# A change to a kernel

A Trainium2 kernel in raw Bass. Each change is traced through the code before it is run; then its result is given, and at the end why.

## The inputs

From the reference program:

~~~python
D_MODEL = 1024
BATCH = 1
SEQ = 256
DEPTH = 2
DEC_BATCH = 1
DEC_SEQ = 256
PAST_LEN = 128
GRID_W = 64
N_MIXERS = 2
N_RWKV = (DEPTH + 1) // 2
N_ATTN = DEPTH // 2
RW_HEAD = 64
RW_HEADS = D_MODEL // RW_HEAD
LORA_W = 64
LORA_A = 64
LORA_V = 32
LORA_G = 128
GN_EPS = 64e-5
AT_HEAD = 128
AT_QH = D_MODEL // AT_HEAD
AT_KVH = 2
AT_GROUP = AT_QH // AT_KVH
Q_BLOCK = 128
ROPE_THETA = 10000.0
D_FF = 2816
NORM_EPS = 1e-6
F32 = jnp.float32
kernel_name = 'hybrid_rwkv7_axial_gqa_encoder'
_drawn_inputs = setup_inputs
def setup_inputs(seed: int = 0) -> dict:
    key = jax.random.key(seed)
    ks = iter(jax.random.split(key, 48))
    D, F, H, N = D_MODEL, D_FF, RW_HEADS, RW_HEAD
    NR, NA = N_RWKV, N_ATTN
    def nrm(shape, scale):
        return jax.random.normal(next(ks), shape, F32) * scale
    def uni(shape, lo, hi):
        return jax.random.uniform(next(ks), shape, F32, lo, hi)
    qkv_w = (AT_QH + 2 * AT_KVH) * AT_HEAD
    return {
        'x_prompt': nrm((BATCH, SEQ, D), 1.0),
        'x_sample': nrm((DEC_BATCH, DEC_SEQ, D), 1.0),
        'c_prompt': nrm((BATCH, D), 1.0),
        'c_sample': nrm((DEC_BATCH, D), 1.0),
        'ada_w': nrm((DEPTH, D, 6 * D), 0.5 * D ** -0.5),
        'ada_b': nrm((DEPTH, 6 * D), 0.02),
        'norm_g': 1.0 + nrm((DEPTH, 4, D), 0.02),
        'rw_mu': uni((NR, 6, D), 0.0, 1.0),
        'rw_rkv': nrm((NR, 3, D, D), D ** -0.5),
        'rw_w0': uni((NR, 2, D), -6.0, -1.0),
        'rw_wA': nrm((NR, 2, D, LORA_W), D ** -0.5),
        'rw_wB': nrm((NR, 2, LORA_W, D), 0.1 * LORA_W ** -0.5),
        'rw_a0': nrm((NR, 2, D), 0.1),
        'rw_aA': nrm((NR, 2, D, LORA_A), D ** -0.5),
        'rw_aB': nrm((NR, 2, LORA_A, D), 0.1 * LORA_A ** -0.5),
        'rw_gA': nrm((NR, D, LORA_G), D ** -0.5),
        'rw_gB': nrm((NR, LORA_G, D), LORA_G ** -0.5),
        'rw_kk': 0.85 + nrm((NR, D), 0.02),
        'rw_ka': 1.0 + nrm((NR, D), 0.02),
        'rw_rk': nrm((NR, H, N), 0.1),
        'rw_lnx': jnp.stack([1.0 + nrm((NR, D), 0.02), nrm((NR, D), 0.02)], axis=1),
        'rw_o': nrm((NR, D, D), D ** -0.5),
        'rw_v0': nrm((NR - 1, D), 0.1),
        'rw_vA': nrm((NR - 1, D, LORA_V), D ** -0.5),
        'rw_vB': nrm((NR - 1, LORA_V, D), LORA_V ** -0.5),
        'at_qkv': nrm((NA, D, qkv_w), D ** -0.5),
        'at_qk_g': 1.0 + nrm((NA, 2, AT_HEAD), 0.02),
        'at_o': nrm((NA, D, D), D ** -0.5),
        'ffn_up': nrm((DEPTH, D, 2 * F), D ** -0.5),
        'ffn_conv_w': nrm((DEPTH, 3, F), 3 ** -0.5),
        'ffn_conv_b': nrm((DEPTH, F), 0.02),
        'ffn_down': nrm((DEPTH, F, D), F ** -0.5),
    }
def setup_inputs(seed=0):
    import zlib
    import numpy as np
    out = dict(_drawn_inputs(seed))
    spreads = {}
    factors = {'norm_g': 2.855,
     'rw_wA': 38.657,
     'rw_wB': 37.186,
     'rw_a0': 4.645,
     'rw_aA': 4.864,
     'rw_aB': 4.948,
     'rw_kk': 38.84,
     'rw_ka': 4.883,
     'at_qk_g': 8.0,
     'ffn_conv_b': 7.969}
    for name, (base, spread) in spreads.items():
        noise = np.random.default_rng([zlib.crc32(name.encode()), seed]).standard_normal(out[name].shape)
        drawn = base * np.exp(spread * noise) if base else spread * noise
        out[name] = __import__('jax').numpy.asarray(drawn.astype(out[name].dtype))
    for name, factor in factors.items():
        out[name] = (out[name] * factor).astype(out[name].dtype)
    return out
~~~

## The kernel

This version passes the check below. Parts that the changes do not touch are left out, as marked.

~~~python
from contextlib import ExitStack
import numpy as np
import concourse.bass as bass
from concourse import mybir
F32 = mybir.dt.float32
F32R = mybir.dt.float32r
ALU = mybir.AluOpType
ACT = mybir.ActivationFunctionType
AX_X = mybir.AxisListType.X
P = 128
D = 1024
KT = D // P
NSEQ = 2
SEQ = 256
TOK = NSEQ * SEQ
# ... lines 16 to 19 left out
NDIR = 2
C = 64
NCH = TOK // C
CPS = SEQ // C
LEVELS = 5
# ... lines 25 to 35 left out
C_QKG = C_PAIR + KT * NPP
# ... lines 37 to 39 left out
K_BLK = K_ONES + P
K_ID = K_BLK + P
K_GM = K_ID + P
K_NT = K_GM + NDIR * P
K_M1 = K_NT + NDIR * C
K_LV = K_M1 + NDIR * C
K_RES = K_LV + NDIR * LEVELS * C
K_COS = K_RES + TOK
# ... lines 48 to 54 stand in the diff
    t = np.zeros((P, NCONST), np.float32)
    t[:, K_ONES:K_ONES + P] = 1.0 / D
    head = np.arange(P) // HEAD
    t[:, K_BLK:K_BLK + P] = (head[:, None] == head[None, :]) / HEAD
    t[:, K_ID:K_ID + P] = np.eye(P)
    i = np.arange(C)
    for n in range(NDIR):
        before = (i[:, None] < i[None, :]) if n == 0 else (i[:, None] > i[None, :])
        upto = before | (i[:, None] == i[None, :])
        gm = np.concatenate([before, upto], 1)
        t[:, K_GM + n * P:K_GM + (n + 1) * P] = np.concatenate([gm, gm], 0)
        t[:, K_NT + n * C:K_NT + (n + 1) * C] = np.tile(before.T, (2, 1))
        same = lambda b: (i[:, None] // b) == (i[None, :] // b)
        t[:, K_M1 + n * C:K_M1 + (n + 1) * C] = np.tile((before.T & same(2)) | np.eye(C, dtype=bool), (2, 1))
        for l in range(LEVELS):
            b = 2 ** (l + 1)
            m = (before & same(2 * b) & ~same(b)) | np.eye(C, dtype=bool)
            o = K_LV + (n * LEVELS + l) * C
            t[:, o:o + C] = np.tile(m, (2, 1))
    t[:, K_RES:K_RES + TOK] = (np.arange(TOK) % C != 0)
    tok = np.arange(SEQ)
    npair = AH // 4
    inv = ROPE_THETA ** (-np.arange(npair, dtype=np.float32) / npair)
    ang = np.concatenate([(tok // GRID_W)[:, None] * inv, (tok % GRID_W)[:, None] * inv], -1).astype(np.float32)
    t[:, K_COS:K_COS + SEQ] = np.tile(np.cos(ang).T, (2, 1))
    t[:, K_SIN:K_SIN + SEQ] = np.concatenate([np.sin(ang).T, -np.sin(ang).T], 0)
    t[:, K_EPS] = NORM_EPS
# ... lines 82 to 87 stand in the diff
    ctx = ExitStack()
    ADA = 3
# ... lines 90 to 93 left out
    with ctx:
        sb = lambda name, shape: ctx.enter_context(nc.sbuf_tensor(name, shape, F32))
        sem = lambda name: ctx.enter_context(nc.semaphore(name))
        x_res = sb("x_res", [P, KT, TOK])
        pt = sb("pt", [P, NPARAM])
        ct = sb("ct", [P, NCONST])
# ... lines 100 to 105 left out
        sx = sb("sx", [P, 2, NDIR, NSEQ, P])
# ... lines 107 to 140 left out
        ps = ctx.enter_context(nc.psum_tensor("ps", [P, 8, 512], F32))
        xr, xk, xv = (big[:, n * KT * TOK:(n + 1) * KT * TOK].rearrange("p (k t) -> p k t", k=KT) for n in range(3))
        mix_out = xr
        h_in = h_pad[:, :, :, 1:SEQ + 1]
        off = [0]
# ... lines 146 to 168 stand in the diff
        t_a1, t_b1, s_exc, s_inc, t_bonn, t_bon = (tile(ring[:, 1, :], n) for n in range(6))
        kbn = xt[:, 0:2048].rearrange("p (n c s) -> p n c s", n=NDIR, c=NCH)
        arn = xt[:, 2048:4096].rearrange("p (n c s) -> p n c s", n=NDIR, c=NCH)
# ... lines 172 to 175 left out
        sq2 = (gm_flat[:, 0:TOK], gm_flat[:, TOK:2 * TOK])
        NTMP = 4
# ... lines 178 to 184 stand in the diff
        att_hi = ff_hi[:, 0:KT, :]
        FU = NSEQ * (SEQ + 2)
# ... lines 187 to 189 left out
        out_sum = sx[:, 0, :, :, :].rearrange("p n q i -> p (n q i)")
# ... lines 191 to 209 left out
        ident = ct[:, K_ID:K_ID + P]
# ... lines 211 to 217 left out
        chunks = lambda ap: ap.rearrange("p (c t) -> p c t", c=NCH)
        pc = lambda n: pcur[:, n:n + 1]
        halves = ((0, C), (C, P))
# ... lines 221 to 226 left out
        pe_tick, act_tick, dve_tick, pool_tick = sem("pe_tick"), sem("act_tick"), sem("dve_tick"), sem("pool_tick")
# ... lines 228 to 254 left out
        sys, sys_in, gram, gram_in = sem("sys"), sem("sys_in"), sem("gram"), sem("gram_in")
        tr, tr_in, ident_in = sem("tr"), sem("tr_in"), sem("ident_in")
        xmm, xev, mmm, mev = (pair_of(n) for n in ("xmm", "xev", "mmm", "mev"))
        tmm, tev, fmm, fev = (pair_of(n) for n in ("tmm", "tev", "fmm", "fev"))
        x0_mm, x0_ev, u_mm, u_ev = (pair_of(n) for n in ("x0_mm", "x0_ev", "u_mm", "u_ev"))
        s_mm, s_ev = pair_of("s_mm"), pair_of("s_ev")
        y_mm, y_cp, y_in = sem("y_mm"), sem("y_cp"), sem("y_in")
# ... lines 262 to 278 left out
            def wait(self, n=None):
                if self.n:
                    self.eng.wait_ge(self.own, self.n if n is None else n)
# ... lines 282 to 377 left out
        def _(pe):
            mm, tp = nc.tensor.matmul, nc.tensor.transpose
# ... lines 380 to 485 left out
            def pair(p, before, after):
                a, b = p + 1, p - 1
                w = ring[:, 0, :]
                def next_keys(k):
                    if k == 0:
                        pe.wait_ge(pair_in, 16 * a + 16)
                        later(bon_in, 2 * a)
                    last = mm(ps[:, 7, :], w[:, D + k * P:D + (k + 1) * P], xk[:, k], start=(k == 0), stop=(k == KT - 1))
                    if k == KT - 1:
                        last.then_inc(projected, 1)
                def next_key_squares():
                    pe.wait_ge(evac, 8 * a + 2)
                    mm(ps[:, 7, :], blk, t_sq, start=True, stop=True).then_inc(head_sum, 1)
                def next_lora(f, n):
                    lo, hi = halves[n]
# ... lines 501 to 531 left out
                def next_bonus():
                    pe.wait_ge(evac, 8 * a + 7)
                    pe.wait_ge(bon_in, 2 * a + 1)
                    mm(ps[:, 7, :], blk, t_sq, start=True, stop=True).then_inc(head_sum, 1)
                def group_norm(step):
                    if step == 0:
                        later(norm_root, p + 1)
                        mm(ps[:, 6, :], blk, o_res[:, b, :], start=True, stop=True).then_inc(mean_mm, 1)
                    elif step == 1:
                        pe.wait_ge(dev_sq, b + 1)
                        mm(ps[:, 6, :], blk, c_sq, start=True, stop=True).then_inc(var_mm, 1)
                    else:
                        if after:
                            pe.wait_ge(evac, 8 * a + 4)
# ... lines 546 to 553 stand in the diff
                        for lo, hi in halves:
# ... lines 555 to 610 stand in the diff
                        next_inputs(l)
                    if l == 2 and before:
                        group_norm(2)
                    for n in range(NDIR):
# ... lines 615 to 683 stand in the diff
            def first_inputs():
                w = ring[:, 0, :]
                pe.wait_ge(pair_in, 16)
                def wide(bank, n, src):
                    return product(ps[:, bank, :], w[:, n * D:(n + 1) * D], src)
                def second(bank, f, n):
                    lo, hi = halves[n]
                    mm(ps[:, bank, :], w[lo:hi, (24 + f) * P:(25 + f) * P], lora[lo:hi, f, :],
# ... lines 692 to 697 left out
                mm(ps[:, 6, :], blk, t_sq, start=True, stop=True).then_inc(head_sum, 1)
# ... lines 699 to 702 left out
                mm(ps[:, 7, :], blk, t_sq, start=True, stop=True).then_inc(head_sum, 1)
# ... lines 704 to 709 left out
            mm(ps[:, 6, :], blk, o_res[:, KT - 1, :], start=True, stop=True).then_inc(mean_mm, 1)
            pe.wait_ge(dev_sq, KT)
            mm(ps[:, 2, :], blk, c_sq, start=True, stop=True).then_inc(var_mm, 1)
            pe.wait_ge(gated, KT - 1)
            pe.wait_ge(gate_in, 16 * KT)
            mm(ps[:, 7, :], gbt[:], lora[:, 2, :], start=True, stop=True).then_inc(gate_mm, 1)
# ... lines 716 to 721 left out
            pe.sem_inc(a_pv, 1)
            for m, bank in enumerate((0, 1, 6, 7)):
                piece(w.n + m, m % 2, ps[:, bank, :], att_hi, h_lo, KT, fresh=(m == 0))
                if m >= KVH:
                    pe.wait_ge(a_ev, m - KVH + 1)
                    mm(ps[:, 2 + m - KVH, :], ones, asq[m - KVH], start=True, stop=True).then_inc(a_ss, 1)
# ... lines 728 to 735 left out
            def query_squares(h, s):
                pe.wait_ge(a_ev, KVH + h + 1)
                pe.wait_ge(a_rt, h + KVH - 1)
                mm(ps[:, 2 + s, :], ones, asq[s], start=True, stop=True).then_inc(a_ss, 1)
# ... lines 740 to 789 left out
        def _(act):
            A = nc.scalar.activation
            norms = [0]
            gq, gk = pt[:, C_QKG:C_QKG + 1], pt[:, C_QKG + 1:C_QKG + 2]
# ... lines 794 to 844 left out
            def mlp(l, last_mlp):
                def late_columns(i, s):
                    m = TOK // P
                    act.wait_ge(late_cols[s], i + 1)
                    A(mod[:, bass.ds(m * (ADA_COLS + s) + 2 * m * i, m), :],
                      ps[:, 6 + s, 0:2 * m].rearrange("p (m q) -> p m q", m=m), ACT.Copy).then_inc(late_taken[s], 1)
                def up_round(i, cols, late=False):
                    for s in range(2):
# ... lines 853 to 864 left out
                        for x in range(2):
                            if late and s == 0:
                                act.wait_ge(late_done[x], i + 1)
                                A(late_rows[x], ps[:, 6 + x, :], ACT.Copy).then_inc(late_row[x], 1)
                            elif late:
                                late_columns(i, x)
                def down_round(i, ahead):
                    for s in range(2):
                        for h in range(2):
                            n = w.n + NRAW * i + 2 * s + h
                            used(n)
                            if h == 1:
                                output_squares(2 * i + s, s, ps[:, 4 + s, :])
                                A(o_res[:, bass.ds(2 * i + s, 1), :], ps[:, 4 + s:5 + s, :], ACT.Copy).then_inc(copied, 1)
# ... lines 879 to 894 left out
            def ada(i):
                def columns_out(n):
                    act.wait_ge(ada_cols, ADA * i + n + 1)
                    m = TOK // P
                    A(mod[:, bass.ds(ADA * m * i + m * n, m), :], ps[:, 4 + n, 0:2 * m].rearrange("p (m q) -> p m q", m=m),
                      ACT.Copy).then_inc(ada_taken, 1)
                for n in range(ADA):
                    act.wait_ge(ada_done[n], i + 1)
                    A(ada_rows[n], ps[:, n, :], ACT.Copy).then_inc(ada_row, 1)
# ... lines 904 to 915 left out
            A(lora[:, 0, :], ps[:, 1, :], ACT.Tanh)
# ... lines 917 to 923 stand in the diff
                    act.wait_ge(projected, 6 * a + count)
                    A(dst, ps[:, bank, :], ACT.Sigmoid, bias=pc(col)).then_inc(evac, 1)
                if step == 0:
# ... lines 927 to 930 left out
                    A(t_k, ps[:, bk, :], ACT.Copy).then_inc(evac, 1)
# ... lines 932 to 941 left out
                elif step == 5:
                    act.wait_ge(projected, 6 * a + 5)
                    A(t_r, ps[:, br, :], ACT.Copy).then_inc(evac, 1)
                    sigmoid(6, s_w[1], bw1, 1)
                elif step == 6:
                    act.wait_ge(pair_used, a + 1)
                    A(t_v, ps[:, bv, :], ACT.Copy).then_inc(evac, 1)
                else:
# ... lines 950 to 953 left out
                    act.wait_ge(expd, 6 * a + 3 * n + 2)
# ... lines 955 to 966 stand in the diff
                    A(c_sq, o_res[:, b, :], ACT.Square).then_inc(dev_sq, 1)
# ... lines 968 to 981 stand in the diff
                    if after:
# ... lines 983 to 999 stand in the diff
                        next_inputs(a, 6)
                    if after and j == 3:
                        next_inputs(a, 8)
                act.wait_ge(y_mm, 2 * CPS * (p + 1))
                act.sem_inc(act_tick, 1)
                A(o_res[:, p, :], ps[:, 0, :], ACT.Copy).then_inc(y_cp, 1)
# ... lines 1006 to 1015 left out
            A(c_b_last, ps[:, 2, :], ACT.Sqrt, bias=ct[:, K_EPS + 1:K_EPS + 2]).then_inc(var_root, 1)
# ... lines 1017 to 1031 left out
            for g in range(KVH):
                used(w.n + KVH + g)
                high(w.n + 2 * KVH + g, g, w.slot[g] + 1)
                A(qh[g], ps[:, 6 + g, :], ACT.Copy).then_inc(v_tr, 1)
            w.add(2 * KVH)
            def root_of(n, s):
                act.wait_ge(a_ss, n + 1)
                act.wait_ge(a_q, n - 1)
                A(ars[s], ps[:, 2 + s, :], ACT.Sqrt, scale=float(D // AH), bias=ct[:, K_EPS:K_EPS + 1]).then_inc(a_rt, 1)
# ... lines 1041 to 1046 left out
            for x in range(KVH):
                act.wait_ge(a_ss, x + 1)
                A(ars[x], ps[:, 2 + x, :], ACT.Sqrt, scale=float(D // AH), bias=ct[:, K_EPS:K_EPS + 1]).then_inc(a_rt, 1)
            for s in range(2):
                query(s, s, 1)
                act.wait_ge(a_tr, s + 1)
                A(vh[:, s, :, :], ps[:, 4 + s, :].rearrange("p (b d) -> p b d", b=4), ACT.Copy).then_inc(v_in, 1)
# ... lines 1054 to 1090 left out
        def _(dve):
# ... lines 1092 to 1192 left out
            for s in range(2):
                dve.sem_inc(taken[s], 1)
            dve.sem_inc(copied, NRAW)
            dve.sem_inc(ada_taken, ADA)
            for s in range(2):
                dve.sem_inc(late_taken[s], 1)
            dve.sem_inc(out_sq_added, 2)
            dve.sem_inc(a_o, 2)
# ... lines 1201 to 1211 left out
            for k in range(KT):
# ... lines 1213 to 1218 left out
                for n, dst in ((0, xr), (2, xk), (3, xv)):
                    own(V.scalar_tensor_tensor(seqs(dst[:, k, :]), seqs(x_res[:, k, :]), mu(n, k), h_in[:, k],
# ... lines 1221 to 1228 left out
                                           ALU.add).then_inc(mixed, 1)
                    n_ring += 1
# ... lines 1231 to 1237 stand in the diff
                V.tensor_copy(pcur[:, NPP:NPP + 2], derived[:, bass.ds(a, 1), :].squeeze(1)).then_inc(pcols, 1)
                dve.wait_ge(pcols, a + 1)
# ... lines 1240 to 1258 left out
            def bonus(a, step):
# ... lines 1260 to 1263 left out
                else:
# ... lines 1265 to 1268 left out
                    V.scalar_tensor_tensor(t_bonn, ps[:, 7, :], float(HEAD), t_v, ALU.mult, ALU.mult).then_inc(bon_in, 1)
# ... lines 1270 to 1285 left out
            def last_products(a):
# ... lines 1287 to 1289 left out
                V.tensor_tensor(arn[:, 1, :, C:P], chunks(t_r), chunks(s_inc), ALU.mult).then_inc(prep, 1)
            def centre(b, bank):
                dve.wait_ge(mean_mm, b + 1)
                V.tensor_tensor(o_res[:, b, :], o_res[:, b, :], ps[:, bank, :], ALU.subtract).then_inc(centred, 1)
# ... lines 1294 to 1311 left out
            def pair(p, before, after):
                a, b = p + 1, p - 1
# ... lines 1314 to 1329 stand in the diff
                    pair_columns(a)
                for l in range(LEVELS):
                    for n in range(NDIR):
                        dve.wait_ge(xmm[n], LEVELS * p + l + 1)
# ... lines 1334 to 1343 stand in the diff
                        finish(b, 1)
# ... lines 1345 to 1347 left out
                        rates(a)
# ... lines 1349 to 1376 stand in the diff
                        elif j == 1:
# ... lines 1378 to 1386 left out
            dve.sem_inc(gate_mm, 1)
# ... lines 1388 to 1424 left out
            def normalise(x, dst, n):
# ... lines 1426 to 1428 left out
                V.tensor_tensor(dst, rot[x], ars[x], ALU.mult).then_inc(a_q, 1)
# ... lines 1430 to 1475 left out
        def _(pool):
            own = Own(pool, pool_own)
            G = nc.gpsimd
# ... lines 1479 to 1484 left out
            def high_input(hi):
                for k in range(0, KT, 2):
                    pool.wait_ge(scaled_used, norms[0] * KT + k + 1)
                    G.tensor_copy(seqs(hi[:, k, :]), h_in[:, k]).then_inc(h_high, 1)
# ... lines 1489 to 1511 left out
            def post_norm(src):
# ... lines 1513 to 1515 left out
                for k in range(KT):
# ... lines 1517 to 1520 left out
                    G.tensor_tensor(tmp4[k % NTMP], src[:, k, :], rs, ALU.mult).then_inc(out_scaled, 1)
                norms[0] += 1
            G.memset(sx[:], 0.0)
            G.memset(h_pad[:, :, :, 0:1], 0.0)
# ... lines 1525 to 1533 stand in the diff
                own.wait()
                own(G.tensor_tensor(t_a[1], t_a[1], t_k, ALU.mult))
                own.wait()
                G.tensor_tensor(t_sq, t_a[0], t_a[1], ALU.add).then_inc(kd_sum, 1)
                pool.wait_ge(kd_sum, a + 1)
                pool.wait_ge(scanned, a + 1)
                G.tensor_tensor(s_exc, s_inc, s_w[0], ALU.subtract).then_inc(cum, 1)
                pool.wait_ge(cum, 2 * a + 1)
            def products(a, n):
# ... lines 1543 to 1545 left out
                own(G.tensor_tensor(kbn[:, n, :, 0:C], chunks(t_a[n]), chunks(s_e2), ALU.mult))
# ... lines 1547 to 1553 left out
            def carry(p, first=False):
# ... lines 1555 to 1557 left out
                pool.sem_inc(pool_tick, 1)
                own(G.tensor_copy(pend[:], pendn[:]))
                own.wait()
                G.tensor_copy(ar, arn).then_inc(carried, 1)
            def keep_bonus(p):
                pool.wait_ge(bon_in, 2 * p + 2)
                pool.sem_inc(pool_tick, 1)
                G.tensor_copy(t_bon, t_bonn).then_inc(bon_copied, 1)
            def pair(p, before, after):
                a = p + 1
                carry(p, not before)
# ... lines 1569 to 1581 stand in the diff
                keep_bonus(p)
                pool.wait_ge(bon_copied, p + 1)
                if after:
                    next_keys(a)
                    products(a, 0)
                    products(a, 1)
            next_keys(0)
# ... lines 1589 to 1673 left out
~~~

## The check

Each version is built for the chip and then run in the instruction-level simulator with its race detector on. The run must end, and the outputs must be finite and agree with the reference within bounds. A version can fail by a data race, a semaphore race, a deadlock, NaN or inf, wrong values, a read of memory that it has not written, or a refusal by the build. The simulator fills memory that was never written with NaN and refuses most reads of bytes that still belong to an earlier tile.

## Change 1, to the kernel above

~~~diff
--- before.py
+++ after.py
@@ -48,7 +48,8 @@
 K_SIN = K_COS + SEQ
 K_EPS = K_SIN + SEQ
 K_SEL = K_EPS + 2
-NCONST = K_SEL + NSEQ
+K_EYE = K_SEL + NSEQ
+NCONST = K_EYE + C
 CG = 32
 NCG = P // CG
 def constants():
@@ -82,6 +83,7 @@
     t[:, K_EPS + 1] = GN_EPS
     for q in range(NSEQ):
         t[q::CG, K_SEL + q] = 1.0
+    t[:, K_EYE:K_EYE + C] = np.tile(np.eye(C), (2, 1))
     return t
 def encoder_trunk(nc, xT, cT, params, consts, ada_w, lora_a, pair_w, gate_w, rw_o, at_kv, at_q, at_o,
                   ffn_up, ffn_down, yT):
@@ -146,23 +148,26 @@
         def part(n):
             off[0] += n
             return scan[:, off[0] - n:off[0]]
-        kb = part(2048).rearrange("p (n c s) -> p n c s", n=NDIR, c=NCH)
+        kb_flat = part(2048)
+        kb = kb_flat.rearrange("p (n f c s) -> p n f c s", n=NDIR, f=2, c=NCH)
         ar = part(2048).rearrange("p (n c s) -> p n c s", n=NDIR, c=NCH)
         gm_flat = part(4096)
-        gm = gm_flat.rearrange("p (n h c s) -> p n h c s", n=NDIR, h=2, c=NCH)
-        wv = part(1024).rearrange("p (c i) -> p c i", c=NCH)
-        nt = part(2048).rearrange("p (n c s) -> p n c s", n=NDIR, c=NCH)
-        mt = part(2048).rearrange("p (n c s) -> p n c s", n=NDIR, c=NCH)
+        gk = gm_flat[:, 0:2048].rearrange("p (n c s) -> p n c s", n=NDIR, c=NCH)
+        gb = gm_flat[:, 2048:3072].rearrange("p (n c s) -> p n c s", n=NDIR, c=NCH)
+        vt = gm_flat[:, 3072:3584].rearrange("p (c i) -> p c i", c=NCH)
+        ut = part(1024).rearrange("p (n c i) -> p n c i", n=NDIR, c=NCH)
+        nt = part(2048)[:, 0:1024].rearrange("p (n c s) -> p n c s", n=NDIR, c=NCH)
+        mt = part(2048)[:, 0:1024].rearrange("p (n c s) -> p n c s", n=NDIR, c=NCH)
         mc_flat = part(1024)
         mc = mc_flat.rearrange("p (n c s) -> p n c s", n=NDIR, c=NCH)
         xc_flat = part(1024)
         xc = xc_flat.rearrange("p (n c s) -> p n c s", n=NDIR, c=NCH)
-        x0s = xc_flat[0:C, 0:2 * NSEQ * P].rearrange("p (n q i) -> p n q i", n=NDIR, q=NSEQ)
+        x0s = xc_flat[:, 0:2 * NSEQ * C].rearrange("p (n q i) -> p n q i", n=NDIR, q=NSEQ)
         stmp = mc_flat[:, 0:2 * NSEQ * C].rearrange("p (n q i) -> p n q i", n=NDIR, q=NSEQ)
         ht = h_pad[:, :, :, :].rearrange("p k q t -> p (k q t)")
         xt = x_res[:, :, :].rearrange("p k t -> p (k t)")
         tile = lambda area, n: area[:, n * TOK:(n + 1) * TOK]
-        mf = ht[0:C, 0:4 * TOK].rearrange("p (n c h t) -> p n c h t", n=NDIR, c=NCH, h=2)
+        mf = ht[:, 0:2 * TOK].rearrange("p (n c t) -> p n c t", n=NDIR, c=NCH)
         c_sq, c_b = tile(ht, 0), tile(ht, 1)
         c_b_last = tile(xt, 0)
         t_r, t_v, t_nkk, s_e2 = (tile(ht, n) for n in range(4, 8))
@@ -178,7 +183,7 @@
         tmp4 = tuple(gm_flat[:, n * TOK:(n + 1) * TOK] for n in (2, 3, 5, 7))
         rs = gm_flat[:, 4 * TOK:5 * TOK]
         hsum = gm_flat[:, 6 * TOK:7 * TOK]
-        mixb = kb.rearrange("p n c s -> p (n c s)")
+        mixb = kb_flat
         mix4 = tuple(mixb[:, n * TOK:(n + 1) * TOK] for n in range(4))
         arf = ar.rearrange("p n c s -> p (n c s)")
         h_lo = h_lo_pad[:, :, :, 1:SEQ + 1]
@@ -546,8 +551,6 @@
                         pe.wait_ge(gate_in, 16 * b + 16)
                         mm(ps[:, 7, :], gbt[:], lora[:, 2, :], start=True, stop=True).then_inc(gate_mm, 1)
                 pe.wait_ge(prep, 2 * p + 2)
-                if before:
-                    pe.wait_ge(s_ev[0], (CPS - 1) * p)
                 pe.sem_inc(pe_tick, 1)
                 for n in range(NDIR):
                     for c in range(NCH):
@@ -555,56 +558,59 @@
                             last = mm(ps[lo:hi, 2 + n, c * C:(c + 1) * C], arn[lo:hi, n, c, 0:C], kbn[lo:hi, n, c, C:P],
                                       start=True, stop=True)
                     last.then_inc(sys, 1)
-                for g in range(8):
-                    n, h, q = g // 4, (g // 2) % 2, g % 2
+                for g in range(6):
                     bank = (4, 5, 0, 1)[g % 4]
                     if g == 2 and before:
                         pe.wait_ge(y_in, b + 1)
                     if g >= 4:
-                        pe.wait_ge(gram_in, 8 * p + g - 3)
-                    lo, hi = halves[h]
-                    for c in range(4):
-                        last = mm(ps[:, bank, c * P:(c + 1) * P], kbn[lo:hi, n, 4 * q + c, :], arn[lo:hi, n, 4 * q + c, :],
-                                  start=True, stop=True)
+                        pe.wait_ge(gram_in, 6 * p + g - 3)
+                    pe.sem_inc(pe_tick, 1)
+                    for c in range(NCH if g >= 4 else 4):
+                        for lo, hi in halves:
+                            if g < 4:
+                                n, cc = g // 2, 4 * (g % 2) + c
+                                last = mm(ps[lo:hi, bank, c * P:(c + 1) * P], kbn[lo:hi, n, cc, 0:C], arn[lo:hi, n, cc, :],
+                                          start=True, stop=True)
+                            else:
+                                n = g - 4
+                                last = mm(ps[lo:hi, bank, c * C:(c + 1) * C], kbn[lo:hi, n, c, C:P], arn[lo:hi, n, c, C:P],
+                                          start=True, stop=True)
                     last.then_inc(gram, 1)
                     if after:
-                        next_keys(g)
+                        for k in ((0,), (1,), (2,), (3,), (4, 5), (6, 7))[g]:
+                            next_keys(k)
                 if before:
                     group_norm(0)
-                for g in range(6):
-                    bank = (4, 5, 0, 1)[g % 4]
+                for g in range(5):
+                    bank = (0, 1, 4, 5)[g % 4]
                     if g < 4:
-                        pe.wait_ge(gram_in, 8 * p + 5 + g)
+                        pe.wait_ge(gram_in, 6 * p + 3 + g)
                     else:
-                        pe.wait_ge(tr_in, 6 * p + g - 3)
-                        pe.sem_inc(pe_tick, 1)
-                    for c in range(4):
-                        if g < 4:
-                            last = tp(ps[:, bank, c * P:(c + 1) * P], kbn[:, g // 2, 4 * (g % 2) + c, :], ident)
-                        else:
-                            cc = 4 * (g - 4) + c
-                            last = tp(ps[0:C, bank, c * P:(c + 1) * P], t_v[:, cc * C:(cc + 1) * C], ident)
+                        pe.wait_ge(tr_in, 5 * p + 1)
+                    pe.sem_inc(pe_tick, 1)
+                    for c in range(NCH):
+                        for lo, hi in halves:
+                            src = kbn[lo:hi, g // 2, c, (g % 2) * C:(g % 2 + 1) * C] if g < 4 else t_v[lo:hi, c * C:(c + 1) * C]
+                            last = mm(ps[lo:hi, bank, c * C:(c + 1) * C], src, ident[lo:hi, lo:hi], start=True, stop=True)
                     last.then_inc(tr, 1)
-                pe.wait_ge(tr_in, 6 * p + 6)
                 for n in range(NDIR):
                     pe.wait_ge(ident_in, 2 * p + n + 1)
+                    pe.sem_inc(pe_tick, 1)
                     for c in range(NCH):
-                        last = tp(ps[:, 2 * n + c // 4, (c % 4) * P:(c % 4 + 1) * P], mt[:, n, c, :], ident)
-                    last.then_inc(tmm[n], 1)
+                        for lo, hi in halves:
+                            last = mm(ps[lo:hi, 2 + n, c * C:(c + 1) * C], mt[lo:hi, n, c, :], ident[lo:hi, lo:hi],
+                                      start=True, stop=True)
+                    last.then_inc(mmm[n], 1)
+                pe.wait_ge(tr_in, 5 * p + 5)
                 for l in range(LEVELS):
                     for n in range(NDIR):
                         pe.wait_ge(mev[n], LEVELS * p + l + 1)
                         pe.sem_inc(pe_tick, 1)
                         for c in range(NCH):
                             for lo, hi in halves:
-                                last = mm(ps[lo:hi, 4 + n, c * C:(c + 1) * C], nt[lo:hi, n, c, lo:hi], mc[lo:hi, n, c, :],
+                                last = mm(ps[lo:hi, 4 + n, c * C:(c + 1) * C], nt[lo:hi, n, c, :], mc[lo:hi, n, c, :],
                                           start=True, stop=True)
                         last.then_inc(xmm[n], 1)
-                    if l > 0:
-                        for n in range(NDIR):
-                            for c in range(NCH):
-                                last = tp(ps[0:C, 2 * n + c // 4, (c % 4) * P:(c % 4 + 1) * P], mc[:, n, c, :], ident)
-                            last.then_inc(tmm[n], 1)
                     if l == 1 and before:
                         group_norm(1)
                     if after:
@@ -615,69 +621,105 @@
                         if l > 0:
                             pe.wait_ge(tev[n], (LEVELS - 1) * p + l)
                         pe.wait_ge(xev[n], LEVELS * p + l + 1)
+                        pe.sem_inc(pe_tick, 1)
+                        for c in range(NCH):
+                            for lo, hi in halves:
+                                last = mm(ps[lo:hi, 4 + n, c * C:(c + 1) * C], mt[lo:hi, n, c, :], xc[lo:hi, n, c, :],
+                                          start=True, stop=True)
+                        last.then_inc(mmm[n] if l < LEVELS - 1 else fmm[n], 1)
                         if l < LEVELS - 1:
-                            pe.sem_inc(pe_tick, 1)
                             for c in range(NCH):
                                 for lo, hi in halves:
-                                    last = mm(ps[lo:hi, 4 + n, c * C:(c + 1) * C], mt[lo:hi, n, c, lo:hi],
-                                              xc[lo:hi, n, c, :], start=True, stop=True)
-                            last.then_inc(mmm[n], 1)
-                        else:
-                            pe.sem_inc(pe_tick, 1)
-                            for c in range(NCH):
-                                for h, (lo, hi) in enumerate(halves):
-                                    last = mm(ps[0:C, 2 * n + h, c * C:(c + 1) * C], mt[lo:hi, n, c, lo:hi], xc[lo:hi, n, c, :],
+                                    last = mm(ps[lo:hi, 2 + n, c * C:(c + 1) * C], xc[lo:hi, n, c, :], mt[lo:hi, n, c, :],
                                               start=True, stop=True)
-                            last.then_inc(fmm[n], 1)
+                            last.then_inc(tmm[n], 1)
+                chunk = lambda n, q, j: q * CPS + (j if n == 0 else CPS - 1 - j)
+                state = lambda n, q, j, lo, hi: sx[lo:hi, j % 2, n, q, 0:C]
+                def from_values(n, j):
+                    for q in range(NSEQ):
+                        c = chunk(n, q, j)
+                        for lo, hi in halves:
+                            last = mm(ps[lo:hi, 2 + n, q * C:(q + 1) * C], gk[lo:hi, n, c, 0:C], vt[lo:hi, c, :],
+                                      start=(q == 0), stop=(j == 0), skip_group_check=True)
+                    if j == 0:
+                        last.then_inc(x0_mm[n], 1)
+                def from_state(n, j):
+                    for q in range(NSEQ):
+                        for lo, hi in halves:
+                            last = mm(ps[lo:hi, 2 + n, q * C:(q + 1) * C], ar[lo:hi, n, chunk(n, q, j), 0:C],
+                                      state(n, q, j, lo, hi), start=False, stop=True, skip_group_check=True)
+                    last.then_inc(x0_mm[n], 1)
+                def solved(n, j):
+                    pe.wait_ge(x0_ev[n], CPS * p + j + 1)
+                    pe.sem_inc(pe_tick, 1)
+                    for q in range(NSEQ):
+                        for lo, hi in halves:
+                            last = mm(ps[lo:hi, 4 + n, q * C:(q + 1) * C], mf[lo:hi, n, chunk(n, q, j), :],
+                                      x0s[lo:hi, n, q, :], start=True, stop=True)
+                    last.then_inc(u_mm[n], 1)
+                def state_keys(n, j):
+                    for q in range(NSEQ):
+                        c = chunk(n, q, j)
+                        for lo, hi in halves:
+                            mm(ps[lo:hi, 4 + n, 256 + q * C:256 + (q + 1) * C], kb[lo:hi, n, 0, c, :], vt[lo:hi, c, :],
+                               start=(q == 0), stop=False, skip_group_check=True)
+                def state_solved(n, j):
+                    for q in range(NSEQ):
+                        c = chunk(n, q, j)
+                        for lo, hi in halves:
+                            last = mm(ps[lo:hi, 4 + n, 256 + q * C:256 + (q + 1) * C], kb[lo:hi, n, 1, c, :],
+                                      ut[lo:hi, n, c, :], start=False, stop=True, skip_group_check=True)
+                    last.then_inc(s_mm[n], 1)
+                def output_known(n, j):
+                    for q in range(NSEQ):
+                        c = chunk(n, q, j)
+                        o = slice(c * C, (c + 1) * C)
+                        for lo, hi in halves:
+                            if j > 0:
+                                mm(ps[lo:hi, n, o], state(n, q, j, lo, hi), ar[lo:hi, n, c, C:P], start=(q == 0), stop=False,
+                                   skip_group_check=True)
+                            mm(ps[lo:hi, n, o], vt[lo:hi, c, :], gk[lo:hi, n, c, C:P], start=(j == 0 and q == 0), stop=False,
+                               skip_group_check=True)
+                def output_solved(n, j):
+                    for q in range(NSEQ):
+                        c = chunk(n, q, j)
+                        for lo, hi in halves:
+                            last = mm(ps[lo:hi, n, c * C:(c + 1) * C], ut[lo:hi, n, c, :], gb[lo:hi, n, c, :], start=False,
+                                      stop=True, skip_group_check=True)
+                    last.then_inc(y_mm, 1)
                 pe.wait_ge(carried, p + 1)
+                pe.sem_inc(pe_tick, 1)
                 for j in range(CPS):
-                    cs = [[q * CPS + (j if n == 0 else CPS - 1 - j) for q in range(NSEQ)] for n in range(NDIR)]
-                    st = sx[:, j % 2]
                     for n in range(NDIR):
                         if j == 0:
-                            pe.wait_ge(fev[n], p + 1)
+                            from_values(n, j)
                         else:
                             pe.wait_ge(s_ev[n], (CPS - 1) * p + j)
-                        pe.sem_inc(pe_tick, 1)
-                        for q in range(NSEQ):
-                            c, o = cs[n][q], q * P
-                            if j > 0:
-                                mm(ps[0:C, 4 + n, o:o + P], ar[:, n, c, 0:C], st[:, n, q, :], start=True, stop=False)
-                            for h in range(2):
-                                last = mm(ps[0:C, 4 + n, o + h * C:o + (h + 1) * C], gm[0:C, n, h, c, 0:C],
-                                          wv[0:C, c, h * C:(h + 1) * C], start=(j == 0), stop=(j == 0 or h == 1))
-                        last.then_inc(x0_mm[n], 1)
+                            pe.sem_inc(pe_tick, 1)
+                            from_state(n, j)
                     if j == 0 and after:
                         next_wide(2, xv, range(4, 8))
                     for n in range(NDIR):
-                        pe.wait_ge(x0_ev[n], CPS * p + j + 1)
-                        pe.sem_inc(pe_tick, 1)
-                        for q in range(NSEQ):
-                            for h in range(2):
-                                o = 256 + q * P + h * C
-                                last = mm(ps[C:P, 4 + n, o:o + C], mf[:, n, cs[n][q], h, :],
-                                          x0s[:, n, q, h * C:(h + 1) * C], start=True, stop=True)
-                        last.then_inc(u_mm[n], 1)
+                        output_known(n, j)
+                    if j == 0:
+                        for n in range(NDIR):
+                            pe.wait_ge(fev[n], p + 1)
+                    for n in range(NDIR):
+                        solved(n, j)
                     if j == 1 and after:
                         next_bonus()
                     if j < CPS - 1:
                         for n in range(NDIR):
-                            pe.wait_ge(u_ev[n], CPS * p + j + 1)
-                            for q in range(NSEQ):
-                                last = mm(ps[:, 4 + n, q * P:(q + 1) * P], kb[:, n, cs[n][q], :], wv[:, cs[n][q], :],
-                                          start=True, stop=True)
-                            last.then_inc(s_mm[n], 1)
+                            state_keys(n, j)
+                        for n in range(NDIR):
+                            from_values(n, j + 1)
                     for n in range(NDIR):
-                        if j == CPS - 1:
-                            pe.wait_ge(u_ev[n], CPS * p + j + 1)
-                        for q in range(NSEQ):
-                            c = cs[n][q]
-                            if j > 0:
-                                mm(ps[:, n, c * C:(c + 1) * C], st[:, n, q, :], ar[:, n, c, C:P], start=True, stop=False)
-                            for h, (lo, hi) in enumerate(halves):
-                                last = mm(ps[lo:hi, n, c * C:(c + 1) * C], wv[:, c, lo:hi], gm[:, n, h, c, C:P],
-                                          start=(j == 0), stop=True)
-                        last.then_inc(y_mm, 1)
+                        pe.wait_ge(u_ev[n], CPS * p + j + 1)
+                        pe.sem_inc(pe_tick, 1)
+                        if j < CPS - 1:
+                            state_solved(n, j)
+                    for n in range(NDIR):
+                        output_solved(n, j)
             def later(s, v):
                 if not isinstance(v, int) or v > 0:
                     pe.wait_ge(s, v)
@@ -917,7 +959,6 @@
             A(lora[:, 1, :], ps[:, 2, :], ACT.Copy)
             A(lora[:, 2, :], ps[:, 3, :], ACT.Sigmoid)
             barrier(act)
-            pairs = [ps[:, 2 * n:2 * n + 2, :].rearrange("p b (c s) -> p (b c) s", s=P) for n in range(NDIR)]
             def next_inputs(a, step, banks=(7, 6, 6, 7, 7, 7, 7, 7)):
                 bk, br, bv, bw0, bw1, ba0, ba1, bn = banks
                 def sigmoid(count, dst, bank, col):
@@ -955,12 +996,9 @@
                     A(s_inc, s_inc, ACT.Exp, scale=-DECAY).then_inc(expd, 1)
             def pair(p, before, after):
                 a, b = p + 1, p - 1
-                for g in range(6):
-                    act.wait_ge(tr, 6 * p + g + 1)
-                    bank = (4, 5, 0, 1)[g % 4]
-                    dst = kb[:, g // 2, 4 * (g % 2):4 * (g % 2) + 4, :] if g < 4 else wv[0:C, 4 * (g - 4):4 * (g - 3), :]
-                    src = ps[:, bank, :] if g < 4 else ps[0:C, bank, :]
-                    A(dst, src.rearrange("p (c s) -> p c s", c=4), ACT.Copy).then_inc(tr_in, 1)
+                for g in range(5):
+                    act.wait_ge(tr, 5 * p + g + 1)
+                    A(kb[:, g // 2, g % 2] if g < 4 else vt, chunks(ps[:, (0, 1, 4, 5)[g % 4], :]), ACT.Copy).then_inc(tr_in, 1)
                 if before:
                     act.wait_ge(centred, b + 1)
                     act.sem_inc(act_tick, 1)
@@ -968,14 +1006,9 @@
                 if after:
                     next_inputs(a, 0)
                 for n in range(NDIR):
-                    act.wait_ge(tmm[n], LEVELS * p + 1)
-                    A(mc[0:C, n, :, :], pairs[n][0:C, :, 0:C], ACT.Copy)
-                    A(mc[C:P, n, :, :], pairs[n][C:P, :, C:P], ACT.Copy).then_inc(mev[n], 1)
+                    act.wait_ge(mmm[n], LEVELS * p + 1)
+                    A(mc[:, n, :, :], chunks(ps[:, 2 + n, :]), ACT.Copy).then_inc(mev[n], 1)
                 for l in range(LEVELS):
-                    if l > 0:
-                        act.wait_ge(tmm[0], LEVELS * p + l + 1)
-                        A(mt[0:C, 0, :, 0:C], pairs[0][0:C, :, 0:C], ACT.Copy)
-                        A(mt[C:P, 0, :, C:P], pairs[0][0:C, :, C:P], ACT.Copy).then_inc(tev[0], 1)
                     if l == 1 and before:
                         act.wait_ge(var_mm, b + 1)
                         A(c_b, ps[:, 6, :], ACT.Sqrt, bias=ct[:, K_EPS + 1:K_EPS + 2]).then_inc(var_root, 1)
@@ -983,17 +1016,17 @@
                         next_inputs(a, l + 1)
                     if l < LEVELS - 1:
                         for n in range(NDIR):
-                            act.wait_ge(mmm[n], (LEVELS - 1) * p + l + 1)
+                            act.wait_ge(mmm[n], LEVELS * p + l + 2)
                             A(mc[:, n, :, :], chunks(ps[:, 4 + n, :]), ACT.Copy).then_inc(mev[n], 1)
+                        act.wait_ge(tmm[0], (LEVELS - 1) * p + l + 1)
+                        A(mt[:, 0, :, :], chunks(ps[:, 2, :]), ACT.Copy).then_inc(tev[0], 1)
                 for n in range(NDIR):
                     act.wait_ge(fmm[n], p + 1)
-                    for h in range(2):
-                        last = A(mf[:, n, :, h, :], chunks(ps[0:C, 2 * n + h, :]), ACT.Copy)
-                    last.then_inc(fev[n], 1)
+                    A(mf[:, n, :, :], chunks(ps[:, 4 + n, :]), ACT.Copy).then_inc(fev[n], 1)
                 for j in range(CPS):
                     for n in range(NDIR):
                         act.wait_ge(x0_mm[n], CPS * p + j + 1)
-                        A(x0s[:, n, :, :], ps[0:C, 4 + n, 0:2 * P].rearrange("p (q i) -> p q i", q=NSEQ),
+                        A(x0s[:, n, :, :], ps[:, 2 + n, 0:2 * C].rearrange("p (q i) -> p q i", q=NSEQ),
                           ACT.Copy).then_inc(x0_ev[n], 1)
                     if after and j == 1:
                         next_inputs(a, 7)
@@ -1231,7 +1264,6 @@
             biases(ADA_FIRST * ADA * TOK // P, 6 * KT)
             own.wait()
             barrier(dve)
-            pairs = [ps[:, 2 * n:2 * n + 2, :].rearrange("p b (c s) -> p (b c) s", s=P) for n in range(NDIR)]
             res = ct[:, K_RES:K_RES + TOK]
             def pair_columns(a):
                 own(V.tensor_copy(pcur[:, 0:NPP], pt[:, bass.ds(C_PAIR + NPP * a, NPP)]))
@@ -1314,16 +1346,18 @@
                 for n in range(NDIR):
                     dve.wait_ge(sys, 2 * p + n + 1)
                     msk = ct[:, K_NT + n * C:K_NT + (n + 1) * C].unsqueeze(1).broadcast_to([P, NCH, C])
-                    for h, (lo, hi) in enumerate(halves):
-                        last = V.tensor_tensor(nt[lo:hi, n, :, lo:hi], chunks(ps[lo:hi, 2 + n, :]), msk[lo:hi], ALU.mult)
-                    last.then_inc(sys_in, 1)
-                for g in range(8):
-                    dve.wait_ge(gram, 8 * p + g + 1)
-                    n, h, q = g // 4, (g // 2) % 2, g % 2
+                    V.tensor_tensor(nt[:, n, :, :], chunks(ps[:, 2 + n, :]), msk, ALU.mult).then_inc(sys_in, 1)
+                for g in range(6):
+                    dve.wait_ge(gram, 6 * p + g + 1)
+                    n, q = (g // 2, g % 2) if g < 4 else (g - 4, 0)
                     bank = (4, 5, 0, 1)[g % 4]
-                    msk = ct[:, K_GM + n * P:K_GM + (n + 1) * P].unsqueeze(1).broadcast_to([P, 4, P])
-                    V.tensor_tensor(gm[:, n, h, 4 * q:4 * q + 4, :], ps[:, bank, :].rearrange("p (c s) -> p c s", c=4), msk,
-                                    ALU.mult).then_inc(gram_in, 1)
+                    if g < 4:
+                        msk = ct[:, K_GM + n * P:K_GM + (n + 1) * P].unsqueeze(1).broadcast_to([P, 4, P])
+                        V.tensor_tensor(gk[:, n, 4 * q:4 * q + 4, :], ps[:, bank, :].rearrange("p (c s) -> p c s", c=4), msk,
+                                        ALU.mult).then_inc(gram_in, 1)
+                    else:
+                        msk = ct[:, K_GM + n * P + C:K_GM + (n + 1) * P].unsqueeze(1).broadcast_to([P, NCH, C])
+                        V.tensor_tensor(gb[:, n, :, :], chunks(ps[:, bank, :]), msk, ALU.mult).then_inc(gram_in, 1)
                 if before:
                     centre(b, 6)
                 if after:
@@ -1334,10 +1368,9 @@
                         o = K_LV + (n * LEVELS + l) * C
                         msk = ct[:, o:o + C].unsqueeze(1).broadcast_to([P, NCH, C])
                         V.tensor_tensor(xc[:, n, :, :], chunks(ps[:, 4 + n, :]), msk, ALU.mult).then_inc(xev[n], 1)
-                    if l > 0:
-                        dve.wait_ge(tmm[1], LEVELS * p + l + 1)
-                        V.tensor_copy(mt[0:C, 1, :, 0:C], pairs[1][0:C, :, 0:C])
-                        V.tensor_copy(mt[C:P, 1, :, C:P], pairs[1][0:C, :, C:P]).then_inc(tev[1], 1)
+                    if l < LEVELS - 1:
+                        dve.wait_ge(tmm[1], (LEVELS - 1) * p + l + 1)
+                        V.tensor_copy(mt[:, 1, :, :], chunks(ps[:, 3, :])).then_inc(tev[1], 1)
                     if before and l == 1:
                         finish(b, 0)
                     if before and l == 2:
@@ -1349,28 +1382,23 @@
                     if after and l == 4:
                         decays(a)
                 pend4 = pend[:, :, :].rearrange("p n (q c) -> p n q c", q=NSEQ)
-                wv4 = wv.rearrange("p (q c) i -> p q c i", q=NSEQ)
+                ut4 = ut.rearrange("p n (q c) i -> p n q c i", q=NSEQ)
                 for j in range(CPS):
                     for n in range(NDIR):
                         dve.wait_ge(u_mm[n], CPS * p + j + 1)
                         c = j if n == 0 else CPS - 1 - j
-                        V.tensor_copy(wv4[C:P, :, c, :], ps[C:P, 4 + n, 256:512].rearrange("p (q i) -> p q i", q=NSEQ)).then_inc(u_ev[n], 1)
+                        V.tensor_copy(ut4[:, n, :, c, :], ps[:, 4 + n, 0:2 * C].rearrange("p (q i) -> p q i", q=NSEQ)).then_inc(u_ev[n], 1)
                     if j < CPS - 1:
                         for n in range(NDIR):
                             c = j if n == 0 else CPS - 1 - j
                             dve.wait_ge(s_mm[n], (CPS - 1) * p + j + 1)
-                            for h, (lo, hi) in enumerate(halves):
-                                sm = ps[lo:hi, 4 + n, 0:2 * P].rearrange("p (q i) -> p q i", q=NSEQ)[:, :, lo:hi]
-                                if j > 0:
-                                    own(V.tensor_tensor(stmp[lo:hi, n, :, :], sm, sx[lo:hi, j % 2, n, :, lo:hi], ALU.add))
+                            src = ps[:, 4 + n, 256:256 + 2 * C].rearrange("p (q i) -> p q i", q=NSEQ)
                             if j > 0:
+                                own(V.tensor_tensor(stmp[:, n, :, :], src, sx[:, j % 2, n, :, 0:C], ALU.add))
                                 own.wait()
-                            for h, (lo, hi) in enumerate(halves):
-                                sm = ps[lo:hi, 4 + n, 0:2 * P].rearrange("p (q i) -> p q i", q=NSEQ)[:, :, lo:hi]
-                                src = stmp[lo:hi, n, :, :] if j > 0 else sm
-                                last = V.tensor_tensor(sx[lo:hi, (j + 1) % 2, n, :, lo:hi], src,
-                                                       pend4[lo:hi, n, :, c:c + 1].broadcast_to([C, NSEQ, C]), ALU.mult)
-                            last.then_inc(s_ev[n], 1)
+                                src = stmp[:, n, :, :]
+                            V.tensor_tensor(sx[:, (j + 1) % 2, n, :, 0:C], src, pend4[:, n, :, c:c + 1].broadcast_to([P, NSEQ, C]),
+                                            ALU.mult).then_inc(s_ev[n], 1)
                     if after:
                         if j == 0:
                             bonus(a, 0)
@@ -1525,9 +1553,6 @@
             G.memset(h_pad[:, :, :, SEQ + 1:SEQ + 2], 0.0).then_inc(pads_in, 1)
             norms[0] += 1
             barrier(pool)
-            own(G.memset(nt, 0.0))
-            own(G.memset(mt, 0.0))
-            own.wait()
             def next_keys(a):
                 pool.wait_ge(kdf, a + 1)
                 own(G.tensor_tensor(t_a[0], t_a[0], t_k, ALU.mult))
@@ -1569,13 +1594,11 @@
                 pool.wait_ge(carried, p + 1)
                 for n in range(NDIR):
                     pool.wait_ge(sys_in, 2 * p + n + 1)
-                    one = ct[:, K_ID:K_ID + P].unsqueeze(1).broadcast_to([P, NCH, P])
+                    one = ct[:, K_EYE:K_EYE + C].unsqueeze(1).broadcast_to([P, NCH, C])
                     own(G.tensor_tensor(nt[:, n], nt[:, n], one, ALU.add))
                     own.wait()
                     m1 = ct[:, K_M1 + n * C:K_M1 + (n + 1) * C].unsqueeze(1).broadcast_to([P, NCH, C])
-                    own(G.tensor_tensor(mt[0:C, n, :, 0:C], nt[0:C, n, :, 0:C], m1[0:C], ALU.mult))
-                    own.wait()
-                    G.tensor_tensor(mt[C:P, n, :, C:P], nt[C:P, n, :, C:P], m1[C:P], ALU.mult).then_inc(ident_in, 1)
+                    G.tensor_tensor(mt[:, n], nt[:, n], m1, ALU.mult).then_inc(ident_in, 1)
                     pool.wait_ge(ident_in, 2 * p + n + 1)
                 if before:
                     pool.wait_ge(gated, p)
~~~

### Trace

1. Hunks in order.
- Constants: `K_EYE`, 64 more columns of `ct`, holding `eye(C)` tiled over both partition halves.
- `scan` views: `kb` becomes [n,f,c,64]; `gm_flat` splits into `gk`, `gb`, `vt`; `wv` becomes `ut`; `nt`, `mt` become 64 wide; `x0s`, `mf` span 128 partitions; `mixb = kb_flat`.
- PE, start of `pair`: the `s_ev[0]` wait is removed.
- PE, gram: 6 groups, banks 4,5,0,1,4,5. Transposes: 5 groups of identity matmuls, banks 0,1,4,5,0. `mt` transposed into bank 2+n on `mmm`.
- PE, levels: `mmm`/`fmm` in bank 4+n, `tmm` in bank 2+n.
- PE, scan loop: x0 in bank 2+n; u in bank 4+n columns 0:128; state in bank 4+n columns 256:384; y in bank n; `skip_group_check`.
- ACT: `tr` count 5, `mmm` 5, `tmm` 4, copies follow the new banks.
- DVE: `gram` count 6, copies into `nt`, `gk`, `gb`, `mt[:,1]`, `ut4`, `sx[..., 0:C]`.
- Pool: memsets of `nt`, `mt` and their `own.wait()` removed; `K_EYE` added to `nt`.

2. Space and operands. The `part` sizes remain 2048, 2048, 4096, 1024, 2048, 2048, 1024, 1024. `ct` grows by 256 bytes per partition; the total cannot be formed. In every new matmul both operands and the output start at partition `lo` (0 or 64), `ident[lo:hi, lo:hi]` included. Each DVE op has at most one PSUM input, and Pool touches SBUF only. The two halves are different row tiles, but they write partitions 0:64 and 64:128, so different quadrants. The signature behind `skip_group_check` is not printed.

3. Removed memsets. Is anything read unwritten? DVE writes all of `nt[:, n, :, :]` before `sys_in`; Pool waits `sys_in >= 2p+n+1`, then writes all of `mt[:, n]`. `state(...)` reads `sx[lo:hi, j%2, n, q, 0:C]` only for j>0, after DVE's write and `s_ev`. The removed `own.wait()` covered only those two memsets, so nothing else loses its order.

4. Removed `s_ev[0]` wait. In pair p-1 at j=3 PE waits `s_ev[n] >= 3(p-1)+3 = 3p` for both n, and later `u_ev[n] >= 4p`. The last DVE reads of banks 4 and 5 therefore precede gram g=0. For banks 2 and 3, `solved(n,3)` waited `x0_ev[n] >= 4p` before the next `sys` matmuls.

5. Gram and transposes, p=0.
- g=4 (bank 4) waits `gram_in >= 1`, DVE's read of g=0; g=5 (bank 5) waits 2.
- Transposes g=0..3 use banks 0,1,4,5 and wait `gram_in` 3,4,5,6, the reads of gram g=2 (bank 0), g=3 (bank 1), g=4 (bank 4), g=5 (bank 5).
- g=4 reuses bank 0 after `tr_in >= 1`.
- At p=7 the values are 45..48 and 36; DVE reaches 48 and ACT 40.
- `next_keys` still runs k=0..7 in order.
Each bank matches its reader. The waits that keep `products` off `kbn` and guard `t_v` are left out.

6. Levels. The `mt` transpose into bank 2+n waits `ident_in`, which follows `sys_in`, the last read of that bank. `xmm` at l=0 follows `tr_in >= 5p+5`, which frees banks 4 and 5. Per pair `mmm[n]` gets 1+4 = 5 increments; ACT waits 5p+1, then 5p+2..5p+5. `tmm` and `tev` get 4 each; PE waits 4p+1..4p+4 at l=1..4. The `tmm` write into bank 2+n follows `mev[n]` at l=0 and `tev[n]` later. Matmuls complete in program order, so `tmm[0]` also covers the `mmm` read of `mt[:,0]` before ACT overwrites it. `xc^T·mt` is the transpose of `mt^T·xc`, which is what the old transposes supplied. ACT's order (`mmm[0]`, `mmm[1]`, `tmm[0]`) and DVE's (`xmm[0]`, `xmm[1]`, `tmm[1]`) form no cycle with PE's waits.

7. Written-bits in the scan loop. The Trainium skill, "PSUM — Partial Sum Buffer", states that a first matmul clears the bits of the whole bank on its quadrants, and that later groups on disjoint columns overwrite where the bit is clear.
- Bank 2+n: `from_values` starts at q=0 only, q=1 overwrites columns 64:128, `from_state` adds.
- Bank 4+n: `solved` starts come before `state_keys`, and no start lies between `state_keys` and `state_solved`.
- Bank n: the start of `output_known(n,j)` follows `output_solved(n,j-1)`, so finished chunks keep their data.
The sums are sound.

8. Scan loop ordering, banks 0 to 3. `from_values(n,0)` follows `tev[n] >= 4p+4`. `from_values(n,j+1)` follows the `x0_ev[n] >= 4p+j+1` wait inside `solved`. `output_known(n,0)` in banks 0,1 follows `tr_in >= 5p+5`. ACT's `x0s` write aliases `xc[:,0]`; `x0_mm` is raised by a matmul issued after both `fmm` groups. `solved(n,0)` follows `fev[n]`; `solved(n,j>0)` follows `s_ev[n]`. All of these are closed by printed waits.

9. Banks 4 and 5 between `solved` and `u_ev`, p=0, j=0.
- PE: `solved(0,0)` writes `ps[lo:hi, 4, 0:128]` and raises `u_mm[0]` to 1; `solved(1,0)` does the same in bank 5.
- DVE: `dve.wait_ge(u_mm[n], CPS * p + j + 1)`, then `V.tensor_copy(ut4[...], ps[:, 4 + n, 0:2 * C]...)`, a read on all 128 partitions.
- PE continues with `state_keys(n, j)`, which writes `ps[lo:hi, 4 + n, 256 + q * C:...]` on both halves with `start=(q == 0)`.
Does any wait lie between? At j=0 none: `next_bonus` belongs to j=1 and waits on `evac` and `bon_in`. `state_keys` holds no wait. `pe.wait_ge(u_ev[n], CPS * p + j + 1)` comes only after `state_keys` and `from_values(n, j + 1)`. In the old code that wait stood ahead of the state matmuls into bank 4+n.
The bytes are disjoint (columns 0:128 against 256:384), but bank and quadrants are the same. The same PSUM page states that a TensorE write and a VectorE read on one bank and quadrant collide even on disjoint columns, and that guarding must be by bank and quadrant. Both sides are released by the same `solved` matmuls and nothing orders them. The pattern recurs at j=1 and j=2 of every pair; at j=3 `state_keys` is skipped.

10. Remaining places. `state_solved` and `output_solved` read `ut` after `u_ev`. `y_mm` still gets 8 increments per pair, matching `2 * CPS * (p + 1)`. `gb` takes the `upto` mask at `K_GM + n*P + C`, as the old lower-right block did. `mf` overlaps `c_sq` and `c_b` in `ht[:, 0:1024]`, now on all partitions; the reads of `c_b` inside `finish` are left out.

11. Weighing. The counts agree, no wait cycle appears and the accumulations are consistent, so steps 3 to 8 leave no earlier fault. The one fault the printed lines show is step 9: `state_keys(0,0)` writes bank 4 with no order against DVE's copy of u from that bank. The missing order holds on every schedule and is first met in pair 0 at j=0. A pass would require a detector that compares bytes only. The forecast is a data race in the form of a PSUM bank conflict.

Verdict before the run: it fails with a data race (chance of passing: 14 in 100).

### Result

The version failed with a data race.

~~~text
PsumBankConflict: PSUM bank conflict (core 0): DVE READ(ps) and the earlier PE WRITE(ps) both use PSUM bank 4, partitions 0-31, and nothing orders them: the earlier instruction is PE instruction #918 and engine DVE is only synchronized with PE instructions through #911.
Prior Instruction I-1470 :  PE Matmult out=[dt.float32@ps_set+2368:[[4096, 64], [1, 64]]] in=[dt.float32@area_set+19712:[[36096, 64], [1, 64]], dt.float32@area_set+12544:[[36096, 64], [1, 64]]] start_tensor_calc=False stop_tensor_calc=False tile_size=(64, 64) tile_position=(0, 0) 
Current Instruction I-7124 : DVE TensorCopy wait:S[u_mm0]>=1 out=[dt.float32@area_set+20480:[[36096, 128], [256, 2], [1, 64]]] in=[dt.float32@ps_set+2048:[[4096, 128], [1, 128]]]  update:S[u_ev0]++1
~~~

## Trying a fix

Step 9 found this: PE #918 is `state_keys(0, 0)` at q=1, lower half, column 320 of bank 4, while DVE copies columns 0:128 after `u_mm0`, which covers PE only through #911. The `u_ev[n]` wait must precede `state_keys(n, j)`, in both banks.

~~~diff
--- before.py
+++ after.py
@@ -711,6 +711,4 @@
                     if j < CPS - 1:
                         for n in range(NDIR):
-                            state_keys(n, j)
-                        for n in range(NDIR):
                             from_values(n, j + 1)
                     for n in range(NDIR):
@@ -718,4 +716,5 @@
                         pe.sem_inc(pe_tick, 1)
                         if j < CPS - 1:
+                            state_keys(n, j)
                             state_solved(n, j)
                     for n in range(NDIR):
~~~

Every state write to bank 4+n now follows the `u_ev[n]` wait, hence DVE's read; the next `solved` already follows `s_ev[n]` through `from_state` and `x0_ev[n]`. The starts still precede their accumulations, and no count, wait or byte of space changes, so no new cycle arises. `from_values` stays ahead because `x0_ev[n]` guards bank 2+n. The remaining risk is a fault hidden behind the first one, in later levels or left-out lines. Chance of passing: 85 in 100.

The patched version passed the check.

The run confirms that the conflict on banks 4 and 5 is gone and that no second fault stood behind it in the simulator; the patched version was not run on a chip. The patch cures the fault. It gives up the overlap of `state_keys` with DVE's copy of u, while `from_values(n, j + 1)` stays ahead of `u_ev`. The `u_ev` wait could also stand before the old `state_keys` loop, but would then hold back `from_values` too.

## Why change 1 failed

The rule comes from the Trainium skill, "PSUM — Partial Sum Buffer": two engines on one bank and quadrant collide even on disjoint columns. That page reports error 1004 and wrong read data on trn2 when the accesses overlap, so a chip is exposed too (not run). The kernel before the change placed `pe.wait_ge(u_ev[n], CPS * p + j + 1)` ahead of its state matmuls.

The trace in hindsight. Step 9 decided it: it placed the first meeting at p=0, j=0, and noted that the `u_ev` wait comes too late. Steps 2, 5 and 10 left points on unprinted lines: the signature behind `skip_group_check`, the guards of `kbn` and `t_v`, and the reads of `c_b` in `finish`. The patched version keeps those lines, so they pass the simulator. The doubt in step 11 is settled: between two engines in PSUM the detector orders by bank and quadrant, not by bytes. Step 7's reading of the written-bits still fits the patched version, since each `start` in `state_keys` remains after `solved` and before `state_solved` on the same bank.

To carry over. When matmuls are hoisted above a wait to fill idle PE time, check each one's PSUM bank and quadrant against every ScalarE or VectorE read or write that the skipped wait used to cover; disjoint columns of one bank give no protection. When two accumulation groups are then open at once in one bank and quadrant, only the first matmul issued there may carry `start`.
